# A change to a kernel

A Trainium2 kernel in Tile. Each change is traced through the code before it is run; then its result is given, and at the end why.

## The inputs

From the reference program:

~~~python
D_MODEL = 1024
BATCH = 1
SEQ = 512
DEPTH = 1
CHUNK = 64
Q_BLOCK = 128
CONV_DIM = D_MODEL // 2
CONV_WIDTH = 3
N_HEADS = 8
NOPE_DIM = 64
ROPE_DIM = 32
V_DIM = 64
Q_LORA = 384
KV_LORA = 256
ROPE_THETA = 10000.0
D_FF = 2816
PLE_DIM = 256
EPS = 1e-6
QK_DIM = NOPE_DIM + ROPE_DIM
SPLIT_SIZES = (CONV_DIM, CONV_DIM, CONV_DIM, Q_LORA, KV_LORA, ROPE_DIM, D_MODEL, D_MODEL)
N_IN = CONV_DIM * 3 + Q_LORA + KV_LORA + ROPE_DIM + 2 * D_MODEL
DEPTH_2 = 2
N_MIXERS = 3
EXPAND = 2
D_INNER = EXPAND * D_MODEL
GLA_HEADS = 4
GLA_DK = D_MODEL // GLA_HEADS
GLA_DV = D_INNER // GLA_HEADS
GLA_RANK = 16
GLA_GATE_NORM = 16.0
GLA_CHUNK = 64
DSA_HEADS = 16
DSA_HEAD_DIM = D_INNER // DSA_HEADS
IDX_HEADS = 8
IDX_DIM = 64
TOPK_MAX = 256
ATTN_SCALE = DSA_HEAD_DIM ** -0.5
INDEX_SCALE = (IDX_HEADS ** -0.5) * (IDX_DIM ** -0.5)
CONV_WIDTH_2 = 31
ROPE_THETA_2 = 500000.0
DSA_ROT_DIM = DSA_HEAD_DIM // 4
IDX_ROT_DIM = IDX_DIM // 4
ALPHA = (2 * DEPTH_2) ** 0.25
NORM_EPS = 1e-5
def setup_inputs(seed=0):
    out = dict(first_inputs(seed))
    for name, value in second_inputs(seed + 1).items():
        if name != "x":
            out[name + "_2"] = value
    return out
def setup_inputs(seed=0):
    import zlib
    import numpy as np
    out = dict(_drawn_inputs(seed))
    spreads = {}
    factors = {'g_q_lat': 8.0,
     'g_kv_lat': 7.359,
     'b_ffn_conv': 7.149,
     'gla_b_a_2': 7.194,
     'gla_gn_g_2': 8.0}
    for name, (base, spread) in spreads.items():
        noise = np.random.default_rng([zlib.crc32(name.encode()), seed]).standard_normal(out[name].shape)
        drawn = base * np.exp(spread * noise) if base else spread * noise
        out[name] = __import__('jax').numpy.asarray(drawn.astype(out[name].dtype))
    for name, factor in factors.items():
        out[name] = (out[name] * factor).astype(out[name].dtype)
    return out
~~~

## The kernel

This version passes the check below. Parts that the changes do not touch are left out, as marked.

~~~python
from contextlib import ExitStack, contextmanager
import numpy as np
import concourse.bass as bass
import concourse.tile as tile
from concourse import mybir
F32 = mybir.dt.float32
F32R = mybir.dt.float32r
I32 = mybir.dt.int32
BF16 = mybir.dt.bfloat16
U32 = mybir.dt.uint32
AF = mybir.ActivationFunctionType
OP = mybir.AluOpType
AX = mybir.AxisListType
S = 512
D = 1024
NB = 4
DC = D // 128
D_FF = 2816
FC = D_FF // 128
EPS = 1e-6
LN_EPS = 1e-5
ALPHA = 4.0 ** 0.25
QK_SCALE = 96.0 ** -0.5
ATTN_SCALE = 128.0 ** -0.5
INDEX_SCALE = (8 ** -0.5) * (64 ** -0.5)
TOPK = 128
NEG = -1.0e30
FILL = -3.0e38
FULL = slice(0, S)
HALVES = (slice(0, S // 2), slice(S // 2, S))
TAKEN = -3.3e38
AHEAD = 40
ORDER = mybir.DependencyInfo(mybir.DependencyClass.NoSync, mybir.DependencyReason.DATA)
ORDERED = "ordered"
WBUFS = 8
TMP = 6
VEC = {}
# ... lines 38 to 43 left out
NVEC = _n
CON = {}
# ... lines 46 to 50 left out
NCON = _n
# ... lines 52 to 66 left out
    i1 = np.concatenate([inv1, inv1])
# ... lines 68 to 81 left out
def program(tc, a, out, upto=99):
    nc = tc.nc
    top = ExitStack()
    wp = top.enter_context(tc.tile_pool(name="wp", bufs=4, reuse_waits="tile"))
    cp = top.enter_context(tc.tile_pool(name="cp", bufs=1, reuse_waits="tile"))
    sp = top.enter_context(tc.tile_pool(name="sp", bufs=2, reuse_waits="tile"))
    pp = top.enter_context(tc.tile_pool(name="pp", bufs=1, space=bass.MemoryType.PSUM))
    pe = nc.tensor
    class Engine:
        def __init__(self, eng):
            self.eng, self.last = eng, None
        def __getattr__(self, name):
            f = getattr(self.eng, name)
            def call(*args, **kw):
                r = f(*args, **kw).ins
                if ORDERED in self.state:
                    if self.last is not None:
                        tc.add_manual_dep(r, self.last.name, ORDER, reason="order of the program")
                    self.last = r
            return call
# ... lines 102 to 104 left out
    def ordered():
        act.last = dve.last = None
        Engine.state.add(ORDERED)
        yield
        Engine.state.clear()
    top.enter_context(tc.manual_schedule(engines={mybir.EngineType.PE}))
    BUFS = {"mm": 3, "s": 2, "t": 2, "o": 1}
    def bank(tag):
        return pp.tile([128, S], F32, name="ps_" + tag, tag=tag, bufs=BUFS[tag])
    def tmp(name, dt=F32):
        return sp.tile([128, S], dt, name=name, tag="tmp", bufs=TMP)
    def f32v(x):
        return x.bitcast(F32)
    def copy(o_, i_, scale=1.0):
        act.activation(o_, i_, AF.Copy, scale=scale)
    def sub(o_, x, y):
        dve.tensor_tensor(o_, x, y, op=OP.subtract)
    def mul(o_, x, y):
        dve.tensor_tensor(o_, x, y, op=OP.mult)
    def add(o_, x, y):
        dve.tensor_tensor(o_, x, y, op=OP.add)
    def split(hi, lo, src, g=None):
        if g is None:
            copy(hi, src)
            sub(lo, src, f32v(hi))
        else:
            copy(hi, src, scale=g)
            dve.scalar_tensor_tensor(lo, src, g, f32v(hi), op0=OP.mult, op1=OP.subtract)
    class Slab:
        def __init__(self, ap, cols):
            self.cols, self.parts = cols, []
            self.step = 512 if cols % 384 else 384
            self.raw = wp.tile([128, 1024], F32, name="raw", tag="raw", bufs=4)
            with tc.high_priority(offset=AHEAD):
                nc.sync.dma_start(self.raw[:, :cols], ap)
        def split(self, n=2):
            for c in range(len(self.parts) * self.step, self.cols, self.step)[:n]:
                n = min(self.step, self.cols - c)
                hi = wp.tile([128, 512], F32R, name="whi", tag="whi", bufs=WBUFS)
                lo = wp.tile([128, 512], F32R, name="wlo", tag="wlo", bufs=WBUFS)
                with tc.high_priority(offset=AHEAD):
                    copy(hi[:, :n], self.raw[:, c:c + n])
                    sub(lo[:, :n], self.raw[:, c:c + n], f32v(hi[:, :n]))
                self.parts.append((hi, lo))
            return self
        def __call__(self, c, m):
            i, o = c // self.step, c % self.step
            assert o + m <= self.step
            return tuple(t_[:, o:o + m] for t_ in self.parts[i])
    def slab(ap, cols):
        return Slab(ap, cols).split()
    def part(ps, w, off, xs, m=128, k0=0, k1=None, cs=FULL):
        n = len(xs)
        for k in range(k0, n if k1 is None else k1):
            hi, lo = w(off + m * k, m)
            rh, rl = (t_[:, cs] for t_ in xs[k])
            pe.matmul(ps[:m, cs], hi, rh, start=(k == 0), stop=False)
            pe.matmul(ps[:m, cs], hi, rl, start=False, stop=False)
            pe.matmul(ps[:m, cs], lo, rh, start=False, stop=(k == n - 1))
    def proj(w, off, xs, m=128, tag="mm", cs=FULL):
        ps = bank(tag)
        part(ps, w, off, xs, m, cs=cs)
        return ps[:, cs]
    def proj_abreast(tiles, xs, tags=("mm", "mm", "mm")):
        pss = [bank(tag) for tag, _ in zip(tags, tiles)]
        for k in range(len(xs)):
            for ps, (w, off, m) in zip(pss, tiles):
                part(ps, w, off, xs, m, k, k + 1)
        return pss
    def mm3(ps, terms):
        n = len(terms)
        for i, ((lh, ll), (rh, rl)) in enumerate(terms):
            pe.matmul(ps, lh, rh, start=(i == 0), stop=False)
            pe.matmul(ps, lh, rl, start=False, stop=False)
            pe.matmul(ps, ll, rh, start=False, stop=(i == n - 1))
    class Stream:
        def __init__(self, steps=()):
            self.steps = list(steps)
        def run(self, n=1):
            for _ in range(min(n, len(self.steps))):
                self.steps.pop(0)()
        def drain(self):
            self.run(len(self.steps))
    drp = top.enter_context(tc.tile_pool(name="drp", bufs=1, space=bass.MemoryType.DRAM))
    vec = cp.tile([128, NVEC], F32, name="vec")
    nc.scalar.dma_start(vec, a["vec"])
    con = cp.tile([128, CON["decay"]], F32, name="con")
    con2 = cp.tile([128, NCON - CON["inv"]], F32, name="con2")
# ... lines 193 to 195 left out
    ones = cp.tile([128, 1], F32, name="ones")
    dve.memset(ones, 1.0)
    def vcol(name, i):
        return vec[:, VEC[name] + i:VEC[name] + i + 1]
    def ccol(name, i):
        j = CON[name] - CON["inv"] + i
        return con2[:, j:j + 1]
    X = cp.tile([128, DC, S], F32, name="X")
    XH = cp.tile([128, DC, S], F32R, name="XH")
    XL = cp.tile([128, DC, S], F32R, name="XL")
    xs = [(XH[:, c, :], XL[:, c, :]) for c in range(DC)]
    class Acc:
        def __init__(self, name):
            self.t = sp.tile([128, S], F32, name="acc_" + name, tag="acc", bufs=2)
            self.begun = set()
        def begin(self, cs):
            new = not self.begun & {cs.start, "all"}
            self.begun.add("all" if cs == FULL else cs.start)
            return new
        def add(self, src, cs=FULL):
            if self.begin(cs):
                dve.tensor_copy(self.t[:, cs], src)
            else:
                add(self.t[:, cs], self.t[:, cs], src)
        def square(self, src, cs=FULL):
            if self.begin(cs):
                act.activation(self.t[:, cs], src, AF.Square)
                return lambda: None
            q = tmp("sq")[:, cs]
            act.activation(q, src, AF.Square)
            return lambda: add(self.t[:, cs], self.t[:, cs], q)
        def add_square(self, src, cs=FULL):
            self.square(src, cs)()
        def total(self, ps, c, blocks=range(NB)):
            for i, b in enumerate(blocks):
                pe.matmul(ps[:, c + i:c + i + 1], self.t[:, b * 128:(b + 1) * 128], ones, start=True, stop=True)
    def small(name, w=NB):
        return sp.tile([128, w], F32, name=name, tag=name, bufs=2)
    def rsqrt(v, name, w=NB):
        y = small(name, w)
        t = small(name + "_t", w)
        steps = [lambda: dve.tensor_scalar(y.bitcast(I32), v.bitcast(I32), 1, None, op0=OP.logical_shift_right),
                 lambda: dve.tensor_scalar(y.bitcast(I32), y.bitcast(I32), -1.0, float(0x5F3759DF), op0=OP.mult,
                                           op1=OP.add)]
        steps += [lambda: dve.scalar_tensor_tensor(t, y, -0.5, v, op0=OP.mult, op1=OP.mult),
                  lambda: mul(t, t, y),
                  lambda: dve.scalar_tensor_tensor(y, t, 1.5, y, op0=OP.add, op1=OP.mult)] * 3
        return y, steps
    def rms(acc, n, eps, name, blocks=range(NB), tag="t", steps=None):
        w = len(blocks)
        ps = bank(tag)
        acc.total(ps, 0, blocks)
        v = small(name + "_v", w)
        y, more = rsqrt(v, name, w)
        more = [lambda: dve.tensor_scalar(v, ps[:, 0:w], 1.0 / n, eps, op0=OP.mult, op1=OP.add)] + more
        if steps is None:
            run(more)
        else:
            steps += more
        return y
    def run(steps):
        for f in steps:
            f()
    def spread(*rs):
        ps = bank("t")
        cols = [r[:, b:b + 1] for r in rs for b in range(r.shape[1])]
        for b, r in enumerate(cols):
            pe.matmul(ps[:, b * 128:(b + 1) * 128], r.to_broadcast([128, 128]), ident, start=True, stop=True)
        return ps
    def seam(tail, stats, norm, fills, ws, xs_, ms=(128, 128, 128)):
        blocks = (range(0, NB // 2), range(NB // 2, NB))
        for t_ in tail:
            t_(HALVES[0])
        tail[0](HALVES[1])
        steps = []
        r = stats(blocks[0], steps)
        run(steps)
        for t_ in tail[1:]:
            t_(HALVES[1])
        for w in ws:
            w.split(1)
        ps_ = spread(*r)
        fills = list(fills)
        c0, kb = max(len(fills) - 2, 1), round(9.5 - 4 / 3 * len(fills))
        pss = [bank(tag) for tag in ("s", "s", "mm")]
        steps = []
        def some(n=1):
            run(steps[:n])
            del steps[:n]
        def chunks(cs, ps_, after):
            late = []
            for c in range(DC):
                now, then = norm(c, cs, ps_)
                for f in now:
                    f()
                    some()
                run(late)
                some()
                late = then
                after(c)
            run(late)
        def abreast(k0, k1, cs):
            for k in range(k0, k1):
                for p_, w, m in zip(pss, ws, ms):
                    part(p_, w, 0, xs_, m, k, k + 1, cs)
        def after_a(c):
            nonlocal r
            if fills:
                fills.pop(0)()
            if c == 1:
                r = stats(blocks[1], steps)
            if c0 <= c < c0 + len(ws):
                ws[c - c0].split(1)
        with ordered():
            chunks(HALVES[0], ps_, after_a)
            some(len(steps))
            abreast(0, kb, HALVES[0])
            ps_ = spread(*r)
            abreast(kb, DC, HALVES[0])
            chunks(HALVES[1], ps_, lambda c: None)
            abreast(0, DC, HALVES[1])
        return pss
    def pt_view(t_, t):
        v = t_[:, t * 128:(t + 1) * 128]
        return bass.AP(tensor=v.tensor, offset=v.offset, ap=[v.ap[0], [384, t + 1], [1, 128]])
    def pt_tiles(pool, bufs, w=1664):
        hi = pool.tile([128, w], F32R, name="pthi", tag="pthi", bufs=bufs)
        lo = pool.tile([128, w], F32R, name="ptlo", tag="ptlo", bufs=bufs)
        for t_ in (hi, lo):
            nc.gpsimd.memset(t_[:, 1408:1536].bitcast(F32), 0.0)
        return hi, lo
    def pt_terms(pt, j):
        c0 = min(j, 2) * 128
        return c0, tuple(t_[:, j * 384 + c0:j * 384 + S] for t_ in pt)
    def weighted(ps, m, vs, pt):
        for j in range(NB):
            c0, r = pt_terms(pt, j)
            vh, vl = vs[j]
            for i, (l_, r_) in enumerate(((vh, r[0]), (vh, r[1]), (vl, r[0]))):
                pe.matmul(ps[:m, c0:], l_, r_, start=(j == 0 and i == 0), stop=(j == NB - 1 and i == 2))
    def soft_exp(p_, src, scale, nb, sm):
        act.activation(p_, src, AF.Exp, bias=nb, scale=scale, accum_out=sm)
        dve.reciprocal(sm, sm)
        dve.tensor_scalar(p_, p_, sm, None, op0=OP.mult)
    def soft_t(p_, t, pt):
        n = (t + 1) * 128
        ps = bank("t")
        for j in range(t + 1):
            pe.transpose(ps[:, j * 128:(j + 1) * 128], p_[:, j * 128:(j + 1) * 128], ident)
        pv = ps[:, :n].rearrange("p (j c) -> p j c", c=128)
        hi, lo = pt_view(pt[0], t), pt_view(pt[1], t)
        copy(hi, pv)
        sub(lo, pv, f32v(hi))
    def angles(dst, pos, i):
        ang, n_ = tmp("ang"), tmp("turn")
        magic = 12582912.0
        dve.tensor_scalar(ang, pos, ccol("inv", i), None, op0=OP.mult)
        dve.tensor_scalar(n_, ang, float(np.float32(1 / (2 * np.pi))), ccol("off", i), op0=OP.mult, op1=OP.add)
        dve.tensor_scalar(n_, n_, magic, None, op0=OP.add)
        dve.tensor_scalar(n_, n_, magic, None, op0=OP.subtract)
        for c in COS_STEPS:
            dve.scalar_tensor_tensor(ang, n_, -c, ang, op0=OP.mult, op1=OP.add)
        dve.tensor_scalar(ang, ang, ccol("offpi", i), 3.1415925, op0=OP.add, op1=OP.min)
        dve.tensor_scalar(ang, ang, -3.1415925, None, op0=OP.max)
        act.activation(dst, ang, AF.Sin)
    class Emb:
        def __init__(self, name, pt_ap, w_ap):
            self.name, self.pt_ap, self.w_ap = name, pt_ap, w_ap
            self.E, self.away = None, {}
        def load(self, pool):
            self.w = {}
            self.x = []
            for k in range(2):
                pr = tmp("pr")
                nc.sync.dma_start(pr, self.pt_ap[:, k * S:(k + 1) * S])
                h_ = pool.tile([128, S], F32R, name=f"{self.name}h{k}", bufs=1)
                l_ = pool.tile([128, S], F32R, name=f"{self.name}l{k}", bufs=1)
                split(h_, l_, pr)
                self.x.append((h_, l_))
        def hold(self, pool):
            self.E = pool.tile([128, DC, S], F32, name="E" + self.name, bufs=1)
            for i, d in self.away.items():
                nc.sync.dma_start(self.E[:, i, :], d)
        def steps(self, *tiles):
            ws = {j: slab(self.w_ap[j // 2][:, j % 2 * 512:j % 2 * 512 + 512], 512)
                  for j in sorted({i // 2 for i in tiles})}
            return [lambda i=i: self.tile(i, ws[i // 2]) for i in tiles]
        def step(self, *tiles):
            run(self.steps(*tiles))
        def tile(self, i, w):
            ps = proj(w, (i % 2) * 256, self.x)
            if self.E is None:
                t_ = tmp("eaway")
                copy(t_, ps)
                self.away[i] = drp.tile([128, S], F32, name=f"{self.name}d{i}", bufs=1)
                nc.sync.dma_start(self.away[i], t_)
            else:
                copy(self.E[:, i, :], ps)
    def pool(stack, name, side=None, bufs=1):
        return stack.enter_context(tc.tile_pool(name=name, bufs=bufs, reuse_waits="tile", side=side))
    emb1 = Emb("e1", a["pT"], a["w_ple_proj"])
    emb2 = Emb("e2", a["p2T"][0], a["ple_w"][0])
    LAST, LAST_OUT = 3, 6
    FILLS = (0, 1, 2, 3, 4, 5), (), (3, 4, 5, 6), (2, 3, 4), (5, 6, 7)
# ... lines 400 to 406 left out
    for c0, c1 in ((0, 1), (1, 2), (2, 4), (4, 6), (6, 8)):
        with tc.high_priority(offset=AHEAD):
# ... lines 409 to 413 left out
    acc = Acc("x")
    for c in range(DC):
        acc.add_square(X[:, c, :])
    QNH = ap_.tile([128, 3, S], F32R, name="QNH")
    QNL = ap_.tile([128, 3, S], F32R, name="QNL")
    KVH = ap_.tile([128, 2, S], F32R, name="KVH")
    KVL = ap_.tile([128, 2, S], F32R, name="KVL")
    accq, acck = Acc("q"), Acc("kv")
    for i, ps in enumerate(proj_abreast([(lambda c, m, i=i: w_first[c // 128](128 * i, m), 0, 128)
                                         for i in range(3)], xs)):
# ... lines 424 to 426 left out
        ps = proj(slab(w_in[i], 1024), 0, xs, tag="s")
# ... lines 428 to 431 left out
    CV = [X[:, 4 + c, :] for c in range(4)]
    r_u2 = small("ru2")
    mul(r_u2, r_u, r_u)
    def latent(acc_, n, name):
        ps_ = bank("t")
        acc_.total(ps_, 0)
        v = small(name + "_v")
        dve.scalar_tensor_tensor(v, ps_[:, 0:NB], 1.0 / n, r_u2, op0=OP.mult, op1=OP.mult)
        dve.tensor_scalar(v, v, EPS, None, op0=OP.add)
        r, steps = rsqrt(v, name)
        run(steps)
        o_ = small(name + "_r")
        mul(o_, r, r_u)
        return o_
    kr = proj(slab(w_in[2], 1024), 0, xs)
    copy(rub, spread(r_u))
    rub2 = ap_.tile([128, S], F32, name="rub2")
# ... lines 449 to 464 left out
    KT, QT = ([tuple(ap_.tile([128, S], F32R, name=f"{n}{p}{par}") for p in "hl") for par in range(2)]
# ... lines 466 to 479 left out
    mkq = ap_.tile([1, 128], BF16, name="mkq")
    mkk = ap_.tile([1, 128], BF16, name="mkk")
# ... lines 482 to 487 left out
        def c_half(k0, k1):
            if k0 == 0:
                st["ps"] = bank("mm")
                st["w"] = slab(w_in[3 + 3 * c], 1024)
            part(st["ps"], st["w"], 0, xs, 128, k0, k1)
            if k1 == DC:
                st["ac"] = tmp("ac")
                copy(st["ac"], st["ps"])
# ... lines 496 to 510 left out
        def b_half(k0, k1):
            if k0 == 0:
                st["ps"] = bank("mm")
                st["w"] = slab(w_in[5 + 3 * c], 1024)
            part(st["ps"], st["w"], 0, xs, 128, k0, k1)
            if k1 == DC:
                mul(CV[c], st["ps"], CV[c])
# ... lines 518 to 523 left out
    VH = ap_.tile([128, NB, 512], F32R, name="VH")
    VL = ap_.tile([128, NB, 512], F32R, name="VL")
    wv = slab(a["w_kv_v"], 1024)
    for b in range(NB):
        ps = bank("s" if b % 2 else "mm")
# ... lines 529 to 532 left out
    OBH = m1.tile([128, 4, S], F32R, name="OBH")
    OBL = m1.tile([128, 4, S], F32R, name="OBL")
    WQ, PR, MX = {}, {}, {}
    def mla_k(p):
        ps_ = proj(slab(a["w_kv_k"][:, p * 256:(p + 1) * 256], 256), 0, kvn)
        kf = tmp("kf")
        mul(kf, ps_, rkb)
        for par in range(2):
            r = slice(64 * par, 64 * par + 64)
            split(KT[par][0][r, :], KT[par][1][r, :], kf[r, :])
    def mla_q(h):
        if h % 2 == 0:
            WQ[0] = slab(a["w_q_up"][h // 2], 768)
        ps_ = proj(WQ[0], (h % 2) * 384, qn)
        qf = tmp("qf")
        mul(qf, ps_, TO if h % 2 else TE)
        split(QT[h % 2][0], QT[h % 2][1], qf)
    def mla_s(h, t):
# ... lines 551 to 556 left out
        ps_ = bank("s")
# ... lines 558 to 564 left out
        p_ = PR[h, t] = ap_.tile([128, n], F32, name=f"p{t}", tag=f"p{t}")
        soft_exp(p_, ps_[:, :n], srq[:, t:t + 1], nb, sm)
    def mla_av(h, pt):
        ps_ = bank("o")
        par, p = h % 2, h // 2
        m = 64 * (par + 1)
        weighted(ps_, m, [(VH[:, j, p * 128:p * 128 + m], VL[:, j, p * 128:p * 128 + m]) for j in range(NB)], pt)
        o = slice(64 * par, 64 * par + 64)
        split(OBH[o, p, :], OBL[o, p, :], ps_[o, :])
# ... lines 574 to 604 left out
    CH = mx_.tile([128, 4, S], F32R, name="CH")
    CL = mx_.tile([128, 4, S], F32R, name="CL")
    M1 = my_.tile([128, DC, S], F32, name="M1")
    MH = mx_.tile([128, DC, S], F32R, name="MH")
    ML = mx_.tile([128, DC, S], F32R, name="ML")
# ... lines 610 to 615 left out
    for half, (name, src) in enumerate((("w_a_out", ca), ("w_b_out", ob))):
        for i in range(DC):
# ... lines 618 to 621 left out
            if i % 2 == 0:
                wo = slab(a[name][i // 2], 1024)
            ps = proj(wo, (i % 2) * 512, src)
            if half == 0:
                mul(M1[:, i, :], ps, g)
            else:
                mul(g, ps, g)
                add(g, g, M1[:, i, :])
                split(MH[:, i, :], ML[:, i, :], g)
    ms = [(MH[:, c, :], ML[:, c, :]) for c in range(DC)]
    for c in range(DC):
        nc.sync.dma_start(X[:, c, :], xin[:, c * S:(c + 1) * S])
    def post_norm(tail, y, acc_, gname, pre, fills, ws, xs_, ms=(128, 128, 128)):
        nacc = Acc("n") if pre else None
        sums = []
        def norm(c, cs, ps_):
            t_ = tmp("pn")[:, cs]
            x_, h_, l_ = (b_[:, c, cs] for b_ in (X, XH, XL))
            g_ = vcol(pre, c) if pre else None
            def first():
                dve.scalar_tensor_tensor(t_, y[:, c, cs], vcol(gname, c), ps_[:, HALVES[0]], op0=OP.mult, op1=OP.mult)
            def second():
                add(x_, x_, t_)
                copy(h_, x_, 1.0 if g_ is None else g_)
                if pre:
                    sums.append(nacc.square(x_, cs))
            def last():
                if g_ is None:
                    sub(l_, x_, f32v(h_))
                else:
                    dve.scalar_tensor_tensor(l_, x_, g_, f32v(h_), op0=OP.mult, op1=OP.subtract)
                if pre:
                    sums.pop(0)()
            return (first, second), (last,)
        pss = seam(tail, lambda bs, steps: [rms(acc_, D, EPS, "rp", bs, "o", steps)], norm, fills, ws, xs_, ms)
        return pss, nacc
    def rows(w_ap, i0, i1, xs_, pss=(), tags=()):
        for i, ps_ in enumerate(pss):
            yield i, ps_
        for n, i in enumerate(range(i0 + len(pss), i1)):
            yield i, proj(slab(w_ap[i], 1024), 0, xs_, tag=tags[n] if n < len(tags) else "mm")
    def tail_of(w_ap, tiles, xs_, drain, cols=1024):
        ws = [slab(w_ap[i], cols) for i in tiles]
        return [lambda cs, i=i, w=w: drain(i, proj(w, 0, xs_, cs=cs), cs) for i, w in zip(tiles, ws)]
    def first_of(w_ap):
        return [Slab(w_ap[i], 1024) for i in range(3)]
    Y = M1
    acc = Acc("y")
    def drain_o(i, ps, cs=FULL):
        acc.add_square(ps, cs)
        copy(Y[:, i, cs], ps)
    pss = proj_abreast([(slab(a["w_o"][i], 1024), 0, 128) for i in range(3)], ms)
    for i, ps in rows(a["w_o"], 0, DC - LAST, ms, pss, ("s", "s")):
        drain_o(i, ps)
    tail = tail_of(a["w_o"], range(DC - LAST, DC), ms, drain_o)
    mxs.close()
    emb1.hold(pool(phe, "ple", "right"))
    pss, acc = post_norm(tail, Y, acc, "g_mix_post", "g_ffn_pre", emb1.steps(*FILLS[0]),
                         first_of(a["w_ffn_up"]), xs)
    ph.close()
    def finish():
        for c in range(DC):
            nc.sync.dma_start(out[:, c * S:(c + 1) * S], X[:, c, :])
        top.close()
# ... lines 686 to 690 left out
    Y = fp.tile([128, DC, S], F32, name="Y")
    RU = fp.tile([128, S], F32, name="RU")
    def conv_f(i, ps_):
        s_ = fp.tile([128, S], F32, name="up", tag="up", bufs=2)
        mul(s_, ps_, RU)
        t_ = tmp("upt")
        act.activation(t_, s_, AF.Identity, bias=vcol("b_ffn", i), scale=vcol("conv_ffn", 88 + i))
        dve.scalar_tensor_tensor(t_[:, 1:], s_[:, :S - 1], vcol("conv_ffn", 44 + i), t_[:, 1:],
                                 op0=OP.mult, op1=OP.add)
        dve.scalar_tensor_tensor(t_[:, 2:], s_[:, :S - 2], vcol("conv_ffn", i), t_[:, 2:],
                                 op0=OP.mult, op1=OP.add)
        return t_
    fs, gts = {}, {}
    ups = rows(a["w_ffn_up"], 0, 2 * FC, xs, pss, ("mm", "mm", "o"))
    first = [next(ups) for _ in range(4)]
    r = rms(acc, D, EPS, "rf")
    first.append(next(ups))
    copy(RU, spread(r))
    first.append(next(ups))
    def f_tile(k):
        if k >= FC:
            return
        for j in range(2):
            i, ps_ = first.pop(0) if first else next(ups)
            t_ = conv_f(i, ps_)
            if j == 0:
                gt = t_
                act.activation(gt, gt, AF.Gelu_apprx_tanh)
        mul(t_, t_, gt)
        fs[k] = tuple(fp.tile([128, S], F32R, name="f" + n_, tag="f" + n_, bufs=9) for n_ in "hl")
        split(fs[k][0], fs[k][1], t_)
    groups = ((0, 8), (8, 15), (15, 22))
    nacc = Acc("f")
    f_tile(0)
    for gi, (k0, k1) in enumerate(groups):
# ... lines 726 to 729 left out
        n = (k1 - k0) * 128
        last = gi == len(groups) - 1
        def drain_f(i, ps, cs=FULL):
            if gi == 0:
                copy(Y[:, i, cs], ps)
            else:
                add(Y[:, i, cs], ps, Y[:, i, cs])
                if last:
                    nacc.add_square(Y[:, i, cs], cs)
        pss = proj_abreast([(slab(wd[i], n), 0, 128) for i in range(3)], fx)
        for i in range(DC - LAST if last else DC):
            drain_f(i, pss[i] if i < 3 else proj(slab(wd[i], n), 0, fx, tag="s" if i < 5 else "mm"))
    tail = tail_of(wd, range(DC - LAST, DC), fx, drain_f, n)
    pe2 = ExitStack()
    emb2.load(pool(pe2, "ple2x", "right"))
    pss, _ = post_norm(tail, Y, nacc, "g_ffn_post", None, emb1.steps(6, 7) + emb2.steps(0, 1, 2),
                       first_of(a["w_ple_gate"]), xs)
    ph.close()
    if upto < 3:
        phe.close()
        return finish()
    E_ = emb1.E
    nacc = Acc("e")
    def drain_e(i, ps, cs=FULL):
        g = tmp("pg")[:, cs]
        act.activation(g, ps, AF.Sigmoid)
        mul(E_[:, i, cs], E_[:, i, cs], g)
        nacc.add_square(E_[:, i, cs], cs)
    for i, ps in rows(a["w_ple_gate"], 0, DC - LAST, xs, pss):
        drain_e(i, ps)
    pss, _ = post_norm(tail_of(a["w_ple_gate"], range(DC - LAST, DC), xs, drain_e), E_, nacc, "g_ple_post", None,
                       emb2.steps(*FILLS[2]),
                       [Slab(a["gla_a"], 768)] + [Slab(a["gla_qk"][j], 1024) for j in range(2)],
                       xs, (96, 128, 128))
    pe2.close()
    phe.close()
    if upto < 4:
        return finish()
    def ln_ple(layer, tail, s1, s2, emb, last, fills):
        E_ = emb.E
        def stats(bs, steps):
            ps_ = bank("o")
            s1.total(ps_, 0, bs)
            s2.total(ps_, 2, bs)
            mv = small("ln_mv")
            mu, v = mv[:, 0:2], mv[:, 2:4]
            m2, v2, nm = (small("ln_" + n_, 2) for n_ in ("m2", "v", "nm"))
            r, more = rsqrt(v2, "ln_r", 2)
            steps += [lambda: dve.tensor_scalar(mv, ps_[:, 0:4], 1.0 / D, None, op0=OP.mult),
                      lambda: mul(m2, mu, mu),
                      lambda: sub(v, v, m2),
                      lambda: dve.tensor_scalar(v2, v, 0.0, LN_EPS, op0=OP.max, op1=OP.add)]
            steps += more
            steps.append(lambda: dve.scalar_tensor_tensor(nm, mu, -1.0, r, op0=OP.mult, op1=OP.mult))
            return r, nm
        def norm(c, cs, ps_):
            x_, h_, l_ = (b_[:, c, cs] for b_ in (X, XH, XL))
            t_ = tmp("pn")[:, cs]
            g_, b_ = vcol("ln_g", 8 * layer + c), vcol("ln_b", 8 * layer + c)
            def second():
                add(t_, ps_[:, HALVES[1]], t_)
                act.activation(h_, t_, AF.Identity, bias=b_, scale=g_)
                act.activation(x_, t_, AF.Identity, bias=b_, scale=g_)
            return (lambda: mul(t_, ps_[:, HALVES[0]], x_), second), (lambda: sub(l_, x_, f32v(h_)),)
        w_ap = a["ple_gate_w"][layer]
        pss = seam(tail, stats, norm, fills, first_of(w_ap), xs)
        for i, ps_ in rows(w_ap, 0, DC, xs, pss):
            g_ = tmp("pg")
            act.activation(g_, ps_, AF.Sigmoid)
            mul(g_, g_, E_[:, i, :])
            add(X[:, i, :], X[:, i, :], g_)
            if last:
                nc.sync.dma_start(out[:, i * S:(i + 1) * S], X[:, i, :])
        if not last:
            for i in range(DC):
                split(XH[:, i, :], XL[:, i, :], X[:, i, :])
    WO = {}
    def w_out(name, grp, i, ts, sums=None, cs=FULL):
        if i % 2 == 0 and cs.start == 0:
            WO[name, i] = slab(a[name][4 * grp + i // 2], 1024)
        ps_ = proj(WO[name, i - i % 2], (i % 2) * 512, ts, cs=cs)
        x_ = X[:, i, cs]
        if grp == 0:
            dve.scalar_tensor_tensor(x_, x_, ALPHA, ps_, op0=OP.mult, op1=OP.add)
        else:
            add(x_, ps_, x_)
        if sums:
            sums[0].add(x_, cs)
            sums[1].add_square(x_, cs)
    def w_out_tail(name, ts, sums):
        for i in range(DC - LAST_OUT):
            w_out(name, 3, i, ts, sums)
        return [lambda cs, i=i: w_out(name, 3, i, ts, sums, cs) for i in range(DC - LAST_OUT, DC)]
    ph = ExitStack()
    gp = pool(ph, "gla")
    gqs = ExitStack()
    gq = pool(gqs, "glaq")
    dech = gq.tile([128, 384], F32R, name="dech")
    dec = tmp("dec")[:, 0:384]
    nc.sync.dma_start(dec, a["con"][:, CON["decay"]:CON["decay"] + 384])
    copy(dech, dec)
    W2 = gq.tile([128, 1024], F32R, name="W2")
    for c in range(0, 1024, S):
        w2r = tmp("w2r")
        nc.sync.dma_start(w2r[0:96, :], a["gla_w2"][:, c:c + S])
        copy(W2[0:96, c:c + S], w2r[0:96, :])
        sub(W2[32:64, c:c + S], w2r[32:64, :], f32v(W2[32:64, c:c + S]))
    AS = gq.tile([128, S], F32R, name="AS")
    upper = gq.tile([128, 128], U32, name="upper")
    jp = gq.tile([128, 128], F32, name="jp")
# ... lines 840 to 842 left out
    for i in range(2):
        t_ = gq.tile([128, 128], F32, name=f"diag{i}")
        nc.gpsimd.memset(t_, 0.0)
        dg.append(t_)
    GH, GL, EX, VS, ZS, PTS, TS, QKS, GACC, VW = ({} for _ in range(10))
    def gla_decay(h, b):
        if b == 0:
            GH[h] = gq.tile([128, NB, 256], F32R, name="GH", tag="GH")
            GL[h] = gq.tile([128, NB, 256], F32R, name="GL", tag="GL")
        ps_ = bank("s")
        pe.matmul(ps_[:, :256], AS[0:96, b * 128:(b + 1) * 128], W2[0:96, h * 256:(h + 1) * 256],
                  start=True, stop=True)
        e_ = tmp("ge")[:, 0:256]
        act.activation(e_, ps_[:, :256], AF.Abs)
        act.activation(e_, e_, AF.Exp, scale=-1.0)
        act.activation(e_, e_, AF.Ln, bias=1.0)
        dve.scalar_tensor_tensor(e_, ps_[:, :256], 0.0, e_, op0=OP.min, op1=OP.subtract)
        split(GH[h][:, b, :], GL[h][:, b, :], e_)
    def gla_qk_keep(h, j, ps_):
        QKS[h, j] = gq.tile([128, S], F32, name="gqk", tag="gqk", bufs=4)
        copy(QKS[h, j], ps_, scale=1.0 / 16 if j < 2 else 1.0)
    def gla_qk(h, j):
        gla_qk_keep(h, j, proj(slab(a["gla_qk"][4 * h + j], 1024), 0, xs))
    def gla_exp(h, c, b):
        if (c, b) == (0, 0):
            EX[h] = []
        if b == 0:
            EX[h].append((gq.tile([128, 4, S], F32, name="ex", tag="ex", bufs=2),
                          gq.tile([128, 3, 128], F32, name="far", tag="far", bufs=2)))
        ex, far = EX[h][c]
        ps_ = bank("s")
        for i, g_ in enumerate((GH[h], GL[h])):
            pe.matmul(ps_[:, :384], g_[:, b, c * 128:(c + 1) * 128], dech, start=(i == 0), stop=(i == 1))
        bl = slice(b * 128, (b + 1) * 128)
        act.activation(ex[:, 0:3, bl], ps_[:, :384].rearrange("p (a b) -> p a b", a=3), AF.Exp)
        act.activation(ex[:, 3, bl], ps_[:, 0:128], AF.Exp, scale=-1.0)
        if b < NB - 1:
            return
        q_, k_ = QKS[h, c], QKS[h, 2 + c]
        tot = gq.tile([128, 2], F32, name="tot", tag="tot", bufs=2)
        for i in range(2):
            dve.tensor_copy(tot[:, i:i + 1], ex[:, 2, (i + 1) * 128 + 127:(i + 1) * 128 + 128])
        mul(ex[:, 0, :], ex[:, 0, :], k_)
        mul(ex[:, 1, :], ex[:, 1, :], k_)
        mul(ex[:, 2, :], ex[:, 2, :], q_)
        mul(ex[:, 3, :], ex[:, 3, :], q_)
        q2, q3 = ex[:, 2, 256:384], ex[:, 2, 384:512]
        dve.tensor_scalar(far[:, 0, :], q2, tot[:, 0:1], None, op0=OP.mult)
        dve.tensor_scalar(far[:, 2, :], q3, tot[:, 1:2], None, op0=OP.mult)
        dve.tensor_scalar(far[:, 1, :], far[:, 2, :], tot[:, 0:1], None, op0=OP.mult)
    def gla_v(h, b):
        if b == 0:
            VS[h] = tuple(gp.tile([128, NB, S], F32R, name="gv" + n_, tag="gv" + n_) for n_ in "hl")
            VW[0] = [slab(a["gla_v"][4 * h + k], 1024) for k in range(4)]
        vh, vl = VS[h]
        ps_ = bank("mm")
        bl = slice(b * 128, (b + 1) * 128)
        mm3(ps_, [((xs[k][0][:, bl], xs[k][1][:, bl]),
                   VW[0][k // 2](k % 2 * 512, 512)) for k in range(DC)])
        split(vh[:, b, :], vl[:, b, :], ps_)
    def gla_z(h, i):
        if i == 0:
            ZS[h] = gp.tile([128, 4, S], F32, name="gz", tag="gz")
        ps_ = proj(slab(a["gla_z"][4 * h + i], 1024), 0, xs)
        act.activation(ZS[h][:, i, :], ps_, AF.Silu)
# ... lines 908 to 911 left out
        ps_ = bank("t")
# ... lines 913 to 930 left out
    def gla_av(h, vc):
        vh, vl = VS[h]
        ps_ = bank("o" if vc % 2 else "s")
        vb = slice(vc * 128, (vc + 1) * 128)
        weighted(ps_, 128, [(vh[:, j, vb], vl[:, j, vb]) for j in range(NB)], PTS[h])
        if vc == 0:
            GACC[h] = Acc("o")
        GACC[h].add_square(ps_)
        dve.scalar_tensor_tensor(ZS[h][:, vc, :], ps_, vcol("gn_g", 4 * h + vc), ZS[h][:, vc, :],
                                 op0=OP.mult, op1=OP.mult)
    def gla_norm(h, rb):
        th, tl = (t_[:, :].rearrange("p (a b) -> p a b", a=4) for t_ in PTS[h])
        os_ = ZS[h]
        for vc in range(4):
            mul(os_[:, vc, :], rb, os_[:, vc, :])
            split(th[:, vc, :], tl[:, vc, :], os_[:, vc, :])
        TS[h] = [(th[:, c, :], tl[:, c, :]) for c in range(4)]
    act.activation(AS[0:96, :], pss[0][0:96, :], AF.Identity, bias=ccol("a_one", 0)[0:96, :], scale=1.0)
    sub(AS[64:96, :], pss[0][64:96, :], f32v(AS[64:96, :]))
    gla_qk_keep(0, 0, pss[1])
    gla_qk_keep(0, 1, pss[2])
    gla_qk(0, 2)
    gla_decay(0, 0)
    gla_decay(0, 1)
    gla_qk(0, 3)
    gla_decay(0, 2)
    gla_decay(0, 3)
    back = Stream(lambda c=c, b=b: gla_exp(0, c, b) for c in range(2) for b in range(NB))
    for b in range(NB):
        gla_v(0, b)
# ... lines 961 to 1030 left out
    IC = ip.tile([128, S], F32, name="IC")
    IS = ip.tile([128, S], F32, name="IS")
    RC = dp.tile([128, S], F32, name="RC")
    RS = dp.tile([32, S], F32, name="RS")
# ... lines 1035 to 1044 left out
    def rope_idx(ps_):
        t_, u_ = tmp("ixr"), tmp("ixu")
        dve.stream_shuffle(u_, ps_, ixm)
        mul(t_, ps_, IC)
        mul(u_, u_, IS)
        add(t_, t_, u_)
        return t_
    def rope_head(ps_, hi, lo):
        t_, u_ = tmp("hr"), tmp("hu")[0:32, :]
        dve.stream_shuffle(u_, ps_[0:32, :], swm)
        mul(t_, ps_, RC)
        mul(u_, u_, RS)
        add(t_[0:32, :], t_[0:32, :], u_)
        split(hi, lo, t_)
    KIH = ip.tile([128, S], F32R, name="KIH")
    KIL = ip.tile([128, S], F32R, name="KIL")
    VH = dp.tile([128, NB, 128], F32R, name="dvh")
    VL = dp.tile([128, NB, 128], F32R, name="dvl")
    WI = ip.tile([128, NB, 8], F32, name="WI")
    KH = dp.tile([128, S], F32R, name="dkh")
    KL = dp.tile([128, S], F32R, name="dkl")
    SC = [dp.tile([128, 128 * (t + 1)], F32, name=f"SC{t}") for t in range(NB)]
    QS, ZD, QR = {}, {}, {}
    def dsa_z(h):
        ps_ = proj(slab(dw[7 + 2 * h], 1024), 0, xs)
        ZD[h] = zp.tile([128, S], F32, name=f"dz{h}")
        act.activation(ZD[h], ps_, AF.Silu)
    def dsa_q(h):
        qh = zp.tile([128, S], F32R, name="dqh", tag="dqh", bufs=2)
        ql = zp.tile([128, S], F32R, name="dql", tag="dql", bufs=2)
        rope_head(proj(slab(dw[6 + 2 * h], 1024), 0, xs), qh, ql)
        QS[h] = (qh, ql)
    pss = proj_abreast([(slab(dw[i], 1024), 0, 128) for i in range(3)], xs)
    split(KIH, KIL, rope_idx(pss[0]))
    QR[0] = pss[1], pss[2]
    wv = ip.tile([128, 1088], F32, name="wvi")
    nc.sync.dma_start(wv, a["dsa_vw"])
    wv = wv[:, :].rearrange("p (k c) -> p k c", k=DC)
    def dsa_v(b):
        ps_ = bank("sots"[b])
        for k in range(DC):
            pe.matmul(ps_[:, :136], X[:, k, b * 128:(b + 1) * 128], wv[:, k, :], start=(k == 0), stop=(k == DC - 1))
        split(VH[:, b, :], VL[:, b, :], ps_[:, 0:128])
        dve.tensor_scalar(WI[:, b, :], ps_[:, 128:136], INDEX_SCALE, None, op0=OP.mult)
    def idx_stack(h, r_):
        st = ip.tile([128, S], F32R, name="qst", tag="qst", bufs=2)
        a0, b0 = 64 * (h % 2), 64 - 64 * (h % 2)
        copy(st[a0:a0 + 64, :], r_[a0:a0 + 64, :])
        sub(st[b0:b0 + 64, :], r_[a0:a0 + 64, :], f32v(st[a0:a0 + 64, :]))
        return st
# ... lines 1095 to 1124 left out
    MK = SC
# ... lines 1126 to 1129 left out
    for t in range(1, NB):
# ... lines 1131 to 1134 left out
        wk[t] = ip.tile([128, n], F32, name=f"wk{t}")
    def topk_round(t):
        m8 = ip.tile([128, 8], F32, name="m8", tag="m8", bufs=4)
        dve.max(m8, cur[t])
        dve.match_replace(wk[t], m8, cur[t], TAKEN)
        cur[t] = wk[t]
    ROUNDS = TOPK // 8
# ... lines 1142 to 1160 left out
    HG = 4
    def dsa_s(h, t):
# ... lines 1163 to 1168 left out
        ps_ = bank("s")
        mm3(ps_[:, :n], [((qh[:, bl], ql[:, bl]), (KH[:, :n], KL[:, :n]))])
        n = (t + 1) * 128
        p_ = PR[h, t] = tp.tile([128, n], F32, name=f"dp{t}", tag=f"dp{t}")
# ... lines 1173 to 1175 left out
    def dsa_av(h, pt):
        ps_ = bank("o")
        weighted(ps_, 128, [(VH[:, j, :], VL[:, j, :]) for j in range(NB)], pt)
        mul(ZD[h], ps_, ZD[h])
    PR, MX = {}, {}
# ... lines 1181 to 1184 left out
    ts = None
    fill = Stream()
    rest = Stream(lambda h=h: dsa_z(h) for h in range(13, 16))
    for h in range(16):
# ... lines 1189 to 1207 left out
        if h % HG == HG - 1:
            fill.drain()
            ts = []
            for j in range(h - HG + 1, h + 1):
                th = tp.tile([128, S], F32R, name="dth", tag="dth", bufs=HG)
                tl = tp.tile([128, S], F32R, name="dtl", tag="dtl", bufs=HG)
# ... lines 1214 to 1223 left out
    tail = w_out_tail("dsa_w_out", ts, sums)
# ... lines 1225 to 1232 left out
COS_STEPS = (_C1, _C2, _C3, _C4)
def _tiles(w, m=128):
    k, n = w.shape
    return np.ascontiguousarray(
        w.reshape(k // 128, 128, n // m, m).transpose(2, 1, 0, 3).reshape(n // m, 128, k // 128 * m))
def _pairs(w, n):
    t = _tiles(w)
    return np.ascontiguousarray(t.reshape(t.shape[0] // n, n, 128, -1).transpose(0, 2, 1, 3).reshape(
        t.shape[0] // n, 128, -1))
def _moving(w, k=2, m=512):
    n = w.shape[0] // 128
    return np.ascontiguousarray(
        w.reshape(n // k, k, 128, w.shape[1] // m, m).transpose(3, 0, 2, 1, 4).reshape(-1, 128, k * m))
def _cols(v):
    return np.asarray(v).reshape(-1, 128).T
# ... lines 1248 to 1280 left out
    o["w_ffn_up"] = _tiles(i["w_ffn_up"][0][:, fo])
    o["w_ffn_down"] = _tiles(i["w_ffn_down"][0])
    o["w_ple_proj"] = _pairs(i["w_ple_proj"][0], 4)
    o["w_ple_gate"] = _tiles(i["w_ple_gate"][0])
# ... lines 1285 to 1287 left out
    o["gla_qk"] = _tiles(g[:, qk])
# ... lines 1289 to 1293 left out
    o["gla_a"] = _tiles(ga, 96)[0]
# ... lines 1295 to 1322 left out
def kernel(**inputs):
# ... lines 1324 to 1327 left out
    aps = {k[3:]: nc.dram_tensor(k, v.shape, mybir.dt.from_np(v.dtype), kind="ExternalInput").ap()
           for k, v in arrays.items()}
    o = nc.dram_tensor("out_0", (128, DC * S), F32, kind="ExternalOutput").ap()
# ... lines 1331 to 1336 left out
~~~

## The check

Each version is built for the chip and then run in the instruction-level simulator with its race detector on. The run must end, and the outputs must be finite and agree with the reference within bounds. A version can fail by a data race, a semaphore race, a deadlock, NaN or inf, wrong values, a read of memory that it has not written, or a refusal by the build. The simulator fills memory that was never written with NaN and refuses most reads of bytes that still belong to an earlier tile. Tile gives a tile its slot at its first write; tiles of one tag take their slots in the order in which the code first writes them, while other ready work may be reordered; a deadlock over slots is found when the kernel is built.

## Change 1, to the kernel above

~~~diff
--- before.py
+++ after.py
@@ -138,15 +138,18 @@
             with tc.high_priority(offset=AHEAD):
                 nc.sync.dma_start(self.raw[:, :cols], ap)
         def split(self, n=2):
-            for c in range(len(self.parts) * self.step, self.cols, self.step)[:n]:
-                n = min(self.step, self.cols - c)
-                hi = wp.tile([128, 512], F32R, name="whi", tag="whi", bufs=WBUFS)
-                lo = wp.tile([128, 512], F32R, name="wlo", tag="wlo", bufs=WBUFS)
+            for _ in range(min(n, -(-self.cols // self.step) - len(self.parts))):
                 with tc.high_priority(offset=AHEAD):
-                    copy(hi[:, :n], self.raw[:, c:c + n])
-                    sub(lo[:, :n], self.raw[:, c:c + n], f32v(hi[:, :n]))
-                self.parts.append((hi, lo))
+                    self.part()()
             return self
+        def part(self):
+            c = len(self.parts) * self.step
+            n = min(self.step, self.cols - c)
+            hi = wp.tile([128, 512], F32R, name="whi", tag="whi", bufs=WBUFS)
+            lo = wp.tile([128, 512], F32R, name="wlo", tag="wlo", bufs=WBUFS)
+            self.parts.append((hi, lo))
+            copy(hi[:, :n], self.raw[:, c:c + n])
+            return lambda: sub(lo[:, :n], self.raw[:, c:c + n], f32v(hi[:, :n]))
         def __call__(self, c, m):
             i, o = c // self.step, c % self.step
             assert o + m <= self.step
@@ -262,7 +265,7 @@
         for b, r in enumerate(cols):
             pe.matmul(ps[:, b * 128:(b + 1) * 128], r.to_broadcast([128, 128]), ident, start=True, stop=True)
         return ps
-    def seam(tail, stats, norm, fills, ws, xs_, ms=(128, 128, 128)):
+    def seam(tail, stats, norm, fills, ws, nxt, xs_, ms=(128, 128, 128)):
         blocks = (range(0, NB // 2), range(NB // 2, NB))
         for t_ in tail:
             t_(HALVES[0])
@@ -272,11 +275,13 @@
         run(steps)
         for t_ in tail[1:]:
             t_(HALVES[1])
-        for w in ws:
-            w.split(1)
+        for n in range(2):
+            for w in ws[:3 - n]:
+                w.split(1)
+        late_parts = {3: ws[2], 6: nxt, 7: nxt}
         ps_ = spread(*r)
         fills = list(fills)
-        c0, kb = max(len(fills) - 2, 1), round(9.5 - 4 / 3 * len(fills))
+        kb = round(9.5 - 4 / 3 * len(fills))
         pss = [bank(tag) for tag in ("s", "s", "mm")]
         steps = []
         def some(n=1):
@@ -291,8 +296,7 @@
                     some()
                 run(late)
                 some()
-                late = then
-                after(c)
+                late = then + after(c)
             run(late)
         def abreast(k0, k1, cs):
             for k in range(k0, k1):
@@ -304,15 +308,14 @@
                 fills.pop(0)()
             if c == 1:
                 r = stats(blocks[1], steps)
-            if c0 <= c < c0 + len(ws):
-                ws[c - c0].split(1)
+            return (late_parts[c].part(),) if c in late_parts else ()
         with ordered():
             chunks(HALVES[0], ps_, after_a)
             some(len(steps))
             abreast(0, kb, HALVES[0])
             ps_ = spread(*r)
             abreast(kb, DC, HALVES[0])
-            chunks(HALVES[1], ps_, lambda c: None)
+            chunks(HALVES[1], ps_, lambda c: ())
             abreast(0, DC, HALVES[1])
         return pss
     def pt_view(t_, t):
@@ -631,7 +634,7 @@
     ms = [(MH[:, c, :], ML[:, c, :]) for c in range(DC)]
     for c in range(DC):
         nc.sync.dma_start(X[:, c, :], xin[:, c * S:(c + 1) * S])
-    def post_norm(tail, y, acc_, gname, pre, fills, ws, xs_, ms=(128, 128, 128)):
+    def post_norm(tail, y, acc_, gname, pre, fills, ws, nxt, xs_, ms=(128, 128, 128)):
         nacc = Acc("n") if pre else None
         sums = []
         def norm(c, cs, ps_):
@@ -653,18 +656,19 @@
                 if pre:
                     sums.pop(0)()
             return (first, second), (last,)
-        pss = seam(tail, lambda bs, steps: [rms(acc_, D, EPS, "rp", bs, "o", steps)], norm, fills, ws, xs_, ms)
+        pss = seam(tail, lambda bs, steps: [rms(acc_, D, EPS, "rp", bs, "o", steps)], norm, fills, ws, nxt, xs_, ms)
         return pss, nacc
-    def rows(w_ap, i0, i1, xs_, pss=(), tags=()):
+    def rows(w_ap, i0, i1, xs_, pss=(), tags=(), pre=None):
         for i, ps_ in enumerate(pss):
             yield i, ps_
         for n, i in enumerate(range(i0 + len(pss), i1)):
-            yield i, proj(slab(w_ap[i], 1024), 0, xs_, tag=tags[n] if n < len(tags) else "mm")
+            yield i, proj(pre if pre and n == 0 else slab(w_ap[i], 1024), 0, xs_, tag=tags[n] if n < len(tags) else "mm")
     def tail_of(w_ap, tiles, xs_, drain, cols=1024):
         ws = [slab(w_ap[i], cols) for i in tiles]
         return [lambda cs, i=i, w=w: drain(i, proj(w, 0, xs_, cs=cs), cs) for i, w in zip(tiles, ws)]
     def first_of(w_ap):
-        return [Slab(w_ap[i], 1024) for i in range(3)]
+        ws = [Slab(w_ap[i], 1024) for i in range(4)]
+        return ws[:3], ws[3]
     Y = M1
     acc = Acc("y")
     def drain_o(i, ps, cs=FULL):
@@ -676,8 +680,9 @@
     tail = tail_of(a["w_o"], range(DC - LAST, DC), ms, drain_o)
     mxs.close()
     emb1.hold(pool(phe, "ple", "right"))
-    pss, acc = post_norm(tail, Y, acc, "g_mix_post", "g_ffn_pre", emb1.steps(*FILLS[0]),
-                         first_of(a["w_ffn_up"]), xs)
+    fills = emb1.steps(*FILLS[0])
+    ws, nxt = first_of(a["w_ffn_up"])
+    pss, acc = post_norm(tail, Y, acc, "g_mix_post", "g_ffn_pre", fills, ws, nxt, xs)
     ph.close()
     def finish():
         for c in range(DC):
@@ -701,7 +706,7 @@
                                  op0=OP.mult, op1=OP.add)
         return t_
     fs, gts = {}, {}
-    ups = rows(a["w_ffn_up"], 0, 2 * FC, xs, pss, ("mm", "mm", "o"))
+    ups = rows(a["w_ffn_up"], 0, 2 * FC, xs, pss, ("mm", "mm", "o"), nxt)
     first = [next(ups) for _ in range(4)]
     r = rms(acc, D, EPS, "rf")
     first.append(next(ups))
@@ -742,8 +747,9 @@
     tail = tail_of(wd, range(DC - LAST, DC), fx, drain_f, n)
     pe2 = ExitStack()
     emb2.load(pool(pe2, "ple2x", "right"))
-    pss, _ = post_norm(tail, Y, nacc, "g_ffn_post", None, emb1.steps(6, 7) + emb2.steps(0, 1, 2),
-                       first_of(a["w_ple_gate"]), xs)
+    fills = emb1.steps(6, 7) + emb2.steps(0, 1, 2)
+    ws, nxt = first_of(a["w_ple_gate"])
+    pss, _ = post_norm(tail, Y, nacc, "g_ffn_post", None, fills, ws, nxt, xs)
     ph.close()
     if upto < 3:
         phe.close()
@@ -755,12 +761,13 @@
         act.activation(g, ps, AF.Sigmoid)
         mul(E_[:, i, cs], E_[:, i, cs], g)
         nacc.add_square(E_[:, i, cs], cs)
-    for i, ps in rows(a["w_ple_gate"], 0, DC - LAST, xs, pss):
+    for i, ps in rows(a["w_ple_gate"], 0, DC - LAST, xs, pss, (), nxt):
         drain_e(i, ps)
-    pss, _ = post_norm(tail_of(a["w_ple_gate"], range(DC - LAST, DC), xs, drain_e), E_, nacc, "g_ple_post", None,
-                       emb2.steps(*FILLS[2]),
-                       [Slab(a["gla_a"], 768)] + [Slab(a["gla_qk"][j], 1024) for j in range(2)],
-                       xs, (96, 128, 128))
+    tail = tail_of(a["w_ple_gate"], range(DC - LAST, DC), xs, drain_e)
+    fills = emb2.steps(*FILLS[2])
+    ws = [Slab(a["gla_a"], 768)] + [Slab(a["gla_qk"][j], 1024) for j in range(3)]
+    qk_next = ws.pop()
+    pss, _ = post_norm(tail, E_, nacc, "g_ple_post", None, fills, ws, qk_next, xs, (96, 128, 128))
     pe2.close()
     phe.close()
     if upto < 4:
@@ -792,8 +799,9 @@
                 act.activation(x_, t_, AF.Identity, bias=b_, scale=g_)
             return (lambda: mul(t_, ps_[:, HALVES[0]], x_), second), (lambda: sub(l_, x_, f32v(h_)),)
         w_ap = a["ple_gate_w"][layer]
-        pss = seam(tail, stats, norm, fills, first_of(w_ap), xs)
-        for i, ps_ in rows(w_ap, 0, DC, xs, pss):
+        ws, nxt = first_of(w_ap)
+        pss = seam(tail, stats, norm, fills, ws, nxt, xs)
+        for i, ps_ in rows(w_ap, 0, DC, xs, pss, (), nxt):
             g_ = tmp("pg")
             act.activation(g_, ps_, AF.Sigmoid)
             mul(g_, g_, E_[:, i, :])
@@ -861,8 +869,8 @@
     def gla_qk_keep(h, j, ps_):
         QKS[h, j] = gq.tile([128, S], F32, name="gqk", tag="gqk", bufs=4)
         copy(QKS[h, j], ps_, scale=1.0 / 16 if j < 2 else 1.0)
-    def gla_qk(h, j):
-        gla_qk_keep(h, j, proj(slab(a["gla_qk"][4 * h + j], 1024), 0, xs))
+    def gla_qk(h, j, w=None):
+        gla_qk_keep(h, j, proj(w or slab(a["gla_qk"][4 * h + j], 1024), 0, xs))
     def gla_exp(h, c, b):
         if (c, b) == (0, 0):
             EX[h] = []
@@ -949,7 +957,7 @@
     sub(AS[64:96, :], pss[0][64:96, :], f32v(AS[64:96, :]))
     gla_qk_keep(0, 0, pss[1])
     gla_qk_keep(0, 1, pss[2])
-    gla_qk(0, 2)
+    gla_qk(0, 2, qk_next)
     gla_decay(0, 0)
     gla_decay(0, 1)
     gla_qk(0, 3)
~~~

### Trace

1. Hunks in order.
- `Slab.split` now calls a new `part()`. `part()` allocates `whi`/`wlo` (8 slots each), copies, and returns the `sub` as a closure.
- `seam` gains `nxt`. Up front it makes five parts (3, then 2). The sixth comes at c=3 and the two of `nxt` at c=6 and c=7. `c0` is gone, and `late = then + after(c)`.
- `chunks` for half 1 passes `lambda c: ()`.
- `post_norm` forwards `nxt`.
- `rows` takes `pre` for its first own tile.
- `first_of` makes four `Slab`s, so four tiles of tag `raw` (4 slots).
- Three `post_norm` calls build `fills`, then `ws, nxt`. The third uses `gla_qk[2]` as the extra slab.
- `ln_ple` calls `first_of(w_ap)` and then `seam(...)`, and its `rows` takes `nxt`.
- `gla_qk` takes an optional `w`.

2. Does `split` make the same parts? For 1024 columns, 1024 % 384 = 256, so step is 512 and `-(-1024 // 512)` = 2. `split()` runs `part()()` twice with c=0 and c=512. For 768 columns step is 384 and c is 0 and 384. For 896 columns step is 512, and the second part has n = min(512, 384) = 384. For 512 columns there is one part. After one `split(1)`, `len(self.parts)` is 1, so c=512. The counts agree, and `hi` is written by `copy` before `sub` reads it.

3. Does a deferred `sub` come too late for a matmul? `part()` appends `(hi, lo)` at once. The `sub` enters `late`, which runs inside the next chunk or in the final `run(late)`. `abreast(0, kb, HALVES[0])` follows `chunks(HALVES[0], ...)`, so the `lo` of `ws[2]` (c=3) is written by c=4. The `sub` for c=7 is run by `run(late)` at the loop's end. The types also match: `then` is a one-tuple and `after(c)` returns a one-tuple or `()`. This closes at the trailing `run(late)`.

4. `whi` slots in the first `post_norm`. The tail holds 3 slabs, 6 parts. `FILLS[0]` has tiles 0..5, giving slabs j=0,1,2 and 3 parts. Before the chunks come W0a, W1a, W2a, W0b, W1b. With the six tail parts read by matmuls placed earlier on PE, 3 + 5 = 8 parts are live, which fits. At c=3 W2b needs one slot. The fills at c=0 and c=1 have used up the first emb part, so a slot is free. At c=6 and c=7 all six fills have been issued, leaving 6 + 2 = 8. It fits exactly.

5. The second seam has emb slabs for tiles (6,7), (0,1), (2), and the first slab is finished at c=1. The third has tiles 3, (4,5), 6, with its first slab finished at c=0. Both free a slot before c=3 and all slots before c=6. `gla_a` with m=96 reads offsets 0..672, four to a 384-wide part, so the assert `o + m <= self.step` holds (288 + 96 = 384).

6. `raw` slots in these three seams. `tail_of` makes and fully splits its slabs at creation. `emb.steps` does the same through `slab`, and both now run before `first_of`. The four new raws therefore find the earlier ones consumed once the parts get slots. Between `first_of` and the splits in `seam`, no other `raw` is made: the tail lambdas hold `w=w` and call only `proj` and their `drain`. Four live tiles fit four slots.

7. Contents of the extra slab. `first_of` gives `w_ap[3]`, and `rows` with three `pss` uses `pre` at n=0, i=3. `qk_next` is `gla_qk[2]`, used by `gla_qk(0, 2, qk_next)`. `Slab` has no `__len__`, so both truth tests work. The right weights are read.

8. Same question for `ln_ple`: is every `raw` of the tail made before `first_of`? Its tail comes from `w_out_tail`, which first runs i=0,1 and then returns `[lambda cs, i=i: w_out(name, 3, i, ts, sums, cs) for i in range(DC - LAST_OUT, DC)]`, that is i=2..7. In `w_out` stands `if i % 2 == 0 and cs.start == 0: WO[name, i] = slab(...)`. The slabs for i=2, 4, 6 are thus made when the lambda is called with `HALVES[0]`. That call is `for t_ in tail: t_(HALVES[0])`, inside `seam`. `first_of(w_ap)` runs before `seam` is entered.

9. The old count there: `first_of` wrote three raws, R0, R1, R2, which stay unsplit until after the tail. The fourth slot was left. The slab for i=2 took it, was split at once into two parts and gave it back. The slabs for i=4 and i=6 did the same. This progresses.

10. The new count: `first_of` writes R0, R1, R2 and R3 (`nxt`), each by `nc.sync.dma_start(self.raw[:, :cols], ap)`. All four slots of tag `raw` are taken. Then `tail[0](HALVES[0])`, i=2, asks for a fifth `raw`. Its DMA can take a slot only when one of R0..R3 has had all its reads.
- R0 is read by its two parts, in `for n in range(2): for w in ws[:3 - n]: w.split(1)`, written after the whole tail.
- R1 likewise.
- R2's second part is at c=3.
- R3's parts are at c=6 and c=7.

11. Could the scheduler pull R0's splits ahead of the tail, since they carry `high_priority`? Each needs a `whi` and a `wlo` tile. Tiles of one tag are first written in code order. The two `whi` tiles of the i=2 slab come before W0a in the code, and their `copy` reads the fifth `raw`. So W0a waits for the parts of i=2, those wait for the fifth raw's DMA, that waits for R0's release, and R0's release waits for W0a and W0b. The cycle is closed and no priority opens it. More `whi` slots being free would not matter.

12. Could the fifth raw go before R3 instead? R3 is earlier in the code and has the same tag, so it is written first. Could an omitted line pre-make the `WO` slabs? The assignment in `w_out` is unconditional for i even and `cs.start == 0`, so it makes a new slab anyway. The call sites of `ln_ple` are left out, but the printed `tail = w_out_tail("dsa_w_out", ts, sums)` supplies such a tail, and `ln_ple` passes its `tail` to `seam`.

13. Remaining places. SBUF is unchanged, since `bufs` of `raw`, `whi` and `wlo` stay 4, 8 and 8. The PSUM tags are untouched. The moved splits are ACT and DVE instructions on SBUF tiles in the same forms as before.

14. Weighing. The three `post_norm` seams hold, with slots exactly full. The `ln_ple` seam takes a fourth unsplit `raw` before its tail makes its own slabs, and the resulting slot cycle is certain on every schedule. A cycle over slots is found while the kernel is built, before any value is computed. The forecast is a deadlock on tag `raw` at the first `ln_ple`.

Verdict before the run: it deadlocks (chance of passing: 3 in 100).

### Result

The version deadlocked.

~~~text
DeadlockException: Deadlock detected!
Tile raw_10936 (needed by I-10937, InstDMACopy from kernel.py::139) is waiting for a slot of tag 'raw' (without tag= or offset=, a tile's tag is its name) of pool 'wp' (bufs=4); all of that tag's slots are held by raw_10928, raw_10930, raw_10932, raw_10934.
If the tiles on a line above must be live at the same time, raise bufs= for their tag or give some of them another tag.
  line 1339, in kernel: with tile.TileContext(nc) as tc:
~~~

## Trying a fix

Step 10 found it: the holders `raw_10928`, `raw_10930`, `raw_10932` and `raw_10934` are its R0 to R3, all 4 slots of `raw` in pool `wp`. `raw_10936` is the fifth, the i=2 slab that `w_out` makes inside `seam`, and I-10937 is its load.

~~~diff
--- before.py
+++ after.py
@@ -270,4 +270,5 @@
         for t_ in tail:
             t_(HALVES[0])
+        nxt = nxt()
         tail[0](HALVES[1])
         steps = []
@@ -657,5 +658,5 @@
                     sums.pop(0)()
             return (first, second), (last,)
-        pss = seam(tail, lambda bs, steps: [rms(acc_, D, EPS, "rp", bs, "o", steps)], norm, fills, ws, nxt, xs_, ms)
+        pss = seam(tail, lambda bs, steps: [rms(acc_, D, EPS, "rp", bs, "o", steps)], norm, fills, ws, lambda: nxt, xs_, ms)
         return pss, nacc
     def rows(w_ap, i0, i1, xs_, pss=(), tags=(), pre=None):
@@ -800,7 +801,10 @@
             return (lambda: mul(t_, ps_[:, HALVES[0]], x_), second), (lambda: sub(l_, x_, f32v(h_)),)
         w_ap = a["ple_gate_w"][layer]
-        ws, nxt = first_of(w_ap)
-        pss = seam(tail, stats, norm, fills, ws, nxt, xs)
-        for i, ps_ in rows(w_ap, 0, DC, xs, pss, (), nxt):
+        ws, made = [Slab(w_ap[i], 1024) for i in range(3)], []
+        def fourth():
+            made.append(Slab(w_ap[3], 1024))
+            return made[0]
+        pss = seam(tail, stats, norm, fills, ws, fourth, xs)
+        for i, ps_ in rows(w_ap, 0, DC, xs, pss, (), made[0]):
             g_ = tmp("pg")
             act.activation(g_, ps_, AF.Sigmoid)
~~~

In `ln_ple` the fourth slab is now made after the tail's first halves, so three raws wait and the tail's slabs pass through the fourth slot; R3 takes it after the i=6 slab is split. The `post_norm` seams keep their order. With likely two embedding parts, `whi` holds 7 before c=3 and, once the fills are done, 8 at c=7. The left-out fills and faults hidden behind the build error are the remaining risk. Chance of passing: 86 in 100.

The patched version passed the check.

The run confirms that the patched version builds and agrees with the reference in the simulator; it was not run on a chip. The patch cures the fault for the check. It gives up only the fourth load's early place in `ln_ple`, which now comes after the tail's first halves; the splits at c=6 and c=7 stay. The `post_norm` seams need no mending, since `tail_of` makes and splits its slabs early. The forecast's two embedding parts were a guess at left-out lines, and no run counted its 7 and 8 `whi` tiles.

## Why change 1 failed

Tile gives a slot at a tile's first write, and tiles of one tag are first written in code order. A tag therefore cannot have all its slots held by tiles whose releases must all wait for one more tile of that tag. That a release is written later is not enough, since ready work may be reordered. Here the releases must wait: the splits that read the held slabs write `whi` and `wlo` tiles, and those come in code order after the `whi` and `wlo` tiles of the i = 2 slab, which are filled from the fifth `raw`. Before the change, `first_of` left three slabs unsplit, and the fourth `raw` slot served the slabs of i = 2, 4 and 6 in turn.

On a chip. The build stops while the instructions are being ordered, so no program exists and nothing reaches a chip.

The trace in hindsight. The forecast was right, and for the cause that the message bears out. Steps 8 to 11 decided it and hold. Step 14's "at the first `ln_ple`" rests on left-out call sites, and the message names no seam, so that place is only likely. The result settles step 12's doubt whether left-out lines relieve the slots: they do not. The failing build reports only `raw`, and no lack of slots for the 8 parts in step 4. The patched version keeps the order of the `post_norm` seams, and it builds and passes.

To carry over. When a change prefetches one more tile of a tag, count at every caller the tiles held unread against `bufs`, and look inside deferred lambdas for tiles of the same tag that are first written while those are still held. If they exceed `bufs`, ask whether any held tile can be released without the next one, counting the first-write order of other tags.
